# A change to a kernel

A Trainium2 kernel in raw Bass. Each change is traced through the code before it is run; then its result is given, and at the end why.

## The inputs

From the reference program:

~~~python
D_MODEL = 1024
BATCH = 1
SEQ = 256
DEPTH = 1
PLE_DIM = 256
GMLP_WIDTH = 1024
GMLP_GROUPS = 8
GMLP_CHUNK = 128
MOBA_HEADS = 8
MOBA_HEAD_DIM = 128
MOBA_WIDTH = MOBA_HEADS * MOBA_HEAD_DIM
MOBA_BLOCK = 256
MOBA_TOPK = 3
MOBA_QCHUNK = 32
REL_BUCKETS = 32
REL_MAX_DISTANCE = 1024
PEER_HEADS = 8
PEER_N_KEYS = 128
PEER_N_EXPERTS = PEER_N_KEYS * PEER_N_KEYS
PEER_TOPK = 16
PEER_KEY_DIM = 256
PEER_KEY_HALF = PEER_KEY_DIM // 2
PEER_TOK_CHUNK = 128
IN_WIDTHS = (GMLP_WIDTH, GMLP_WIDTH, MOBA_WIDTH, MOBA_WIDTH, MOBA_WIDTH, D_MODEL, D_MODEL)
IN_TOTAL = sum(IN_WIDTHS)
LN_EPS = 1e-5
NEG_INF = -1e30
_first_inputs = first_inputs
_narrow_inputs = first_inputs
DEPTH_2 = 2
N_MIXERS = 3
HEAD_DIM = 64
N_HEADS = D_MODEL // HEAD_DIM
D_FF = 4 * D_MODEL
ROPE_THETA = 10000.0
NORM_EPS = 1e-6
NEG_INF_2 = -1e30
NSA_KV_GROUPS = 4
NSA_CMP_LEN = 32
NSA_CMP_STRIDE = 16
NSA_CMP_HIDDEN = 4 * HEAD_DIM
NSA_SEL_LEN = 64
NSA_TOP_N = 16
NSA_WINDOW = 512
NSA_SEL_QBLOCK = 32
def setup_inputs(seed=0):
    out = dict(first_inputs(seed))
    for name, value in second_inputs(seed + 1).items():
        if name != "x":
            out[name + "_2"] = value
    for name, value in third_inputs(seed + 2).items():
        if name != "x":
            out[name + "_3"] = value
    return out
def setup_inputs(seed=0):
    import zlib
    import numpy as np
    out = dict(_drawn_inputs(seed))
    spreads = {}
    factors = {'norm_g_2': 8.0,
     'nsa_cmp_pos_2': 6.475,
     'fox_b_f_2': 3.433,
     'c_3': 3.462,
     'ada_w_3': 3.309,
     'ada_b_3': 8.0,
     'norm1_w_3': 8.0,
     'norm2_w_3': 8.0,
     'final_norm_w_3': 7.536,
     'm_w_in_3': 7.485,
     'm_i_bias_3': 24.396,
     'm_f_bias_3': 8.0,
     'm_conv_w_3': 8.0,
     'm_conv_b_3': 64.0,
     'm_norm_w_3': 8.0,
     'm_w_out_3': 7.55,
     'h_w_in_3': 6.355,
     'h_norm_w_3': 64.0,
     'h_w_out_3': 6.298,
     'ffn_w_gate_3': 6.019,
     'ffn_w_up_3': 5.619,
     'ffn_w_down_3': 5.657,
     'moe_router_3': 8.0,
     'moe_w_gate_3': 8.0,
     'moe_w_up_3': 7.524,
     'moe_w_down_3': 7.494}
    for name, (base, spread) in spreads.items():
        noise = np.random.default_rng([zlib.crc32(name.encode()), seed]).standard_normal(out[name].shape)
        drawn = base * np.exp(spread * noise) if base else spread * noise
        out[name] = jnp.asarray(drawn.astype(out[name].dtype))
    for name, factor in factors.items():
        out[name] = (out[name] * factor).astype(out[name].dtype)
    return out
~~~

## The kernel

This version passes the check below. Parts that the changes do not touch are left out, as marked.

~~~python
import math
from contextlib import ExitStack, contextmanager
import concourse.bass as bass
import numpy as np
from concourse import mybir
F32 = mybir.dt.float32
F32R = mybir.dt.float32r
BF16 = mybir.dt.bfloat16
U32 = mybir.dt.uint32
ALU = mybir.AluOpType
ACT = mybir.ActivationFunctionType
AX = mybir.AxisListType
P = 128
TOKENS = 256
TT = TOKENS // P
D = 1024
DK = D // P
CHUNK = 4096
RING = 4
WIDE = 512
# ... lines 21 to 25 left out
HEADS_A, HEADS_B, HEADS_C = 8, 16, 8
KEYS, TOPK, PEER_HEADS = 128, 16, 8
GROUPS, REP, HD = 4, 4, 64
N_CMP, CMP_LEN, CMP_STRIDE = 15, 32, 16
FFN_TILES, EXPERTS, EXPERT_TILES = 22, 8, 11
EXTRA = 3
SLOTS = EXPERTS + EXTRA
# ... lines 33 to 35 left out
KEPT = 16
SPAN = 16
GROUP = 8
# ... lines 39 to 90 left out
    rows = [_k_major(a["ada_w_3"][layer][:, n:n + WIDE]) for layer in range(2) for n in range(0, 6 * D, WIDE)]
# ... lines 92 to 136 left out
    gate, up, down = (a[n][0] for n in ("moe_w_gate_3", "moe_w_up_3", "moe_w_down_3"))
# ... lines 138 to 148 left out
    bias = np.concatenate([toeplitz[:, :P, :P], toeplitz[:, P:, :]], 2).transpose(1, 0, 2).reshape(P, -1)
# ... lines 150 to 191 left out
def spread(ap, axis, n):
    shape = list(ap.shape)
    return ap.unsqueeze(axis).broadcast_to(shape[:axis] + [n] + shape[axis:])
class Chain:
    def __init__(self, eng, sem):
        self.eng, self.sem, self.n = eng, sem, 0
# ... lines 198 to 204 left out
        self.rows = []
# ... lines 206 to 224 left out
        end = min(self.taken + n + RING - 1, len(self.widths))
# ... lines 226 to 246 left out
    def wait(self, eng, c, turn=None):
# ... lines 248 to 254 left out
class Parts:
    SLOTS = 4
    def __init__(self, stream, kinds, hi, lo, high_ready, split, block_used):
        self.stream, self.hi, self.lo = stream, hi, lo
# ... lines 259 to 267 left out
    def place(self, buf, b):
# ... lines 269 to 287 left out
        c, _, q = self.blocks[b]
# ... lines 289 to 302 left out
def build(nc, d, widths, offsets):
# ... lines 304 to 314 stand in the diff
        def signals(*names):
            stage[0] += 1
            sems = [nc.alloc_semaphore(f"{n}_{stage[0]}") for n in names]
# ... lines 318 to 330 left out
        eps_rms = sbuf("eps_rms", [P, 1])
# ... lines 332 to 334 left out
        ps = ctx.enter_context(nc.psum_tensor("ps", [P, 8, WIDE], F32))
        loaded = [ctx.enter_context(nc.semaphore(f"chunk_loaded_{i}")) for i in range(RING)]
        quarter_loaded = [ctx.enter_context(nc.semaphore(f"quarter_loaded_{i}")) for i in range(3)]
        used = ctx.enter_context(nc.semaphore("chunk_used"))
        row_used = ctx.enter_context(nc.semaphore("row_used"))
        gates_stored = [ctx.enter_context(nc.semaphore(f"gates_stored_{i}")) for i in range(2)]
        gates_loaded = [ctx.enter_context(nc.semaphore(f"gates_loaded_{i}")) for i in range(KEPT // GROUP)]
        stream = Stream(d["stream"], widths, ring, loaded, used, row_used)
        kept_gates = nc.dram_tensor("kept_gates", (TOKENS // SPAN, P, (KEYS - KEPT) * SPAN), F32, kind="Internal").ap()
        def col(name, n=0, rows=P):
            o = offsets["cols"][name][0] + n
            return cols[0:rows, o:o + 1]
# ... lines 347 to 350 left out
        def product_t(pe, rhs, blocks, at, ready, freed, banks=4):
# ... lines 352 to 365 left out
        def product_n(pe, lhsT, at, ready, freed, tiles=TT, k_tiles=DK):
# ... lines 367 to 380 left out
        PARTS = ("high_ready", "split", "block_used")
        def weight_parts(kinds, sems, mem):
            hi, lo = (sbuf(n, [P, Parts.SLOTS, D], F32R, mem=mem) for n in ("weight_hi", "weight_lo"))
            return Parts(stream, kinds, hi, lo, *sems)
# ... lines 385 to 391 left out
        def parts_t(pe, weights, x_parts, at, ready, freed, x_ready=None, norm=None):
# ... lines 393 to 415 left out
        def parts_n(pe, weights, x_parts, at, ready, freed, x_ready=None, halfway=None):
# ... lines 417 to 455 left out
        def bank_n(at, n=WIDE):
            return ps[:, 4 + 2 * (at % 2):6 + 2 * (at % 2), 0:n]
        ALL_T = [(n * P, P) for n in range(4)]
        def keep_warm(pe, n, bank):
            columns = ones[:].bitcast(BF16)
            for _ in range(n):
                pe.matmul(ps[:, bank, :], columns[:, 0:P], columns, start=True, stop=True, skip_group_check=True)
        def transposes(pe, src, ready, freed, blocks=DK, banks=4, first=0):
# ... lines 464 to 471 left out
        squares = sbuf("squares", [P, TT, 2])
        x_squares = sbuf("x_squares", [P, TT, 2])
# ... lines 474 to 478 left out
        x_root, y_root, first_half = moments[:, :, 0], moments[:, :, 1], spare
        rstd = sbuf("rstd", [P, TT])
# ... lines 481 to 487 left out
        def warm_root(act):
            act.activation(root_of_one[:], ones[:, 0:1], ACT.Sqrt)
        def invert(dve, root, rooted, t, inverted):
            dve.wait_ge(rooted, t + 1)
            dve.reciprocal(rstd[:, t:t + 1], root[:, t:t + 1]).then_inc(inverted, 1)
            dve.wait_ge(inverted, t + 1)
        def mean_square(act, out, of, to):
            return act.activation(out, of, ACT.Square, scale=D ** -0.5, accum_out=to)
# ... lines 496 to 518 left out
        def norm_rows(dve, z, g, b, mean_ready, rooted, inverted, weighed, normed, columns=((slice(0, D),), (slice(0, D),))):
# ... lines 520 to 550 left out
            def __init__(self, sems, xhat):
                self.rooted, self.inverted, self.scaled = sems
                self.xhat = xhat
# ... lines 554 to 719 left out
                def _(sp):
                    sp.dma_start(buf_rel[:], d["rel"]).then_inc(rel_loaded, 16)
                    sp.wait_ge(rel_loaded, 16)
# ... lines 723 to 742 left out
                def _(pool):
                    for g in range(8):
                        pool.wait_ge(mixed_read, g + 1)
                        pool.tensor_tensor(uT[:, g, :], uT[:, g, :], gate[:, g % 2, :], ALU.mult).then_inc(gated, 1)
# ... lines 747 to 775 left out
                def _(sp):
                    stream.feed(sp, 8)
# ... lines 778 to 824 left out
                def _(pool):
                    for b in range(DK):
                        pool.wait_ge(t_read, DK + b + 1)
                        pool.tensor_tensor(mT[:, b, :], mT[:, b, :], part_b[:, b, :], ALU.add).then_inc(summed, 1)
# ... lines 829 to 832 left out
                def _(sp):
                    sp.wait_ge(t_ready, 2 * DK)
                    sp.dma_start(buf_ln[:], d["ln1"]).then_inc(params_loaded, 16)
                    stream.feed(sp, 2)
# ... lines 837 to 880 left out
            def __init__(self, parts):
                self.parts = parts
            def begin(self, sems, mem):
                self.high_ready, self.ready = sems
            def turn(self, pe):
                pe.wait_ge(self.ready, 4)
            def high(self, act, b):
                act.activation(self.parts[0][:, 2 * b:2 * b + 2, :], ps[:, 4 + b, :].rearrange("p (k n) -> p k n", k=2),
                               ACT.Copy).then_inc(self.high_ready, 1)
# ... lines 890 to 894 left out
        class Attention:
            SIGNALS = ("scored", "scores_read", "biased", "exped", "probs_ready", "probs_turned", "turned_copied", "weighted", "dve_step")
            def __init__(self, n, scores, logits, values, out, fresh, gate=None):
                self.n, self.scores, self.logits, self.values, self.out = n, scores, logits, values, out
                self.fresh, self.gate = fresh, gate
                self.part = (slice(0, P), slice(P, TRI))
# ... lines 901 to 970 left out
            def tail(self, act, mixer, weights):
# ... lines 972 to 990 left out
            def fill(self, pe, place):
# ... lines 992 to 996 left out
        def attention(*parts):
            own = Attention(*parts)
            with signals(*Attention.SIGNALS) as sems, ExitStack() as mem:
# ... lines 1000 to 1002 left out
                def _(pe):
                    own.products(pe)
                @block.vector
                def _(dve):
                    own.softmax(dve)
                @block.scalar
                def _(act):
                    for i in range(own.n + 1):
                        if i < own.n:
                            own.exps(act, i)
# ... lines 1013 to 1019 stand in the diff
            turn = RING * per_chunk
            first = stream.taken
            kinds = "f" * (tiles // per_chunk) if rows is None else FORWARD_CHUNKS
            of_tiles = [n for n, of in enumerate(kinds) if of == "f"]
            n_chunks = len(kinds)
            head = 2
# ... lines 1026 to 1034 stand in the diff
                    buffer("down_hi", [P, 2, D], F32R) as down_hi, buffer("down_lo", [P, 2, D], F32R) as down_lo, \
                    ExitStack() as mem:
                x_hi, _, x_both = x_parts
                if work is None:
# ... lines 1039 to 1045 stand in the diff
                def raw(j):
                    o = j % per_chunk * size
# ... lines 1048 to 1076 left out
                def _(pe):
# ... lines 1078 to 1095 left out
                    def down(j, i=None):
# ... lines 1097 to 1099 left out
                        for t in range(TT):
# ... lines 1101 to 1110 left out
                            for c in range(2):
# ... lines 1112 to 1117 stand in the diff
                        for r in which:
# ... lines 1119 to 1121 left out
                        last.then_inc(rows_summed, 1)
# ... lines 1123 to 1127 left out
                    if norm is not None:
                        norm.turn(pe)
                    else:
                        keep_warm(pe, 8, 3)
                    up(0)
                    run(pe, step, tiles - 1)
# ... lines 1134 to 1139 stand in the diff
                        if j % per_chunk == 0:
                            stream.wait(act, first + of_tiles[j // per_chunk], i)
                        act.activation(up_hi[:, j % 2, :], raw(j)[:, 0:n_up], ACT.Copy).then_inc(up_hi_ready, 1)
                    def split_down(j, i=None):
                        if i is not None or j >= 2:
                            act.wait_ge(down_done, later(j - 1, i))
                        act.activation(down_hi[:, j % 2, :], raw(j)[:, n_up:size], ACT.Copy).then_inc(down_hi_ready, 1)
# ... lines 1147 to 1166 left out
                    run(act, step, tiles - 2)
# ... lines 1168 to 1173 stand in the diff
                        dve.wait_ge(up_hi_ready, later(j + 1, i))
                        dve.tensor_tensor(up_lo[:, j % 2, :], raw(j)[:, 0:n_up], up_hi[:, j % 2, :], ALU.subtract).then_inc(up_split, 1)
                    def split_down(j, i=None):
                        dve.wait_ge(down_hi_ready, later(j + 1, i))
                        dve.tensor_tensor(down_lo[:, j % 2, :], raw(j)[:, n_up:size], down_hi[:, j % 2, :],
                                          ALU.subtract).then_inc(down_split, 1)
                    def step(j, i=None):
# ... lines 1181 to 1183 left out
                        dve.tensor_reduce(sums[:, b:b + 1, :] if gates == 1 else sums[:, b], banks, AX.X, ALU.add).then_inc(summed, 1)
# ... lines 1185 to 1212 left out
                    def row_part(r, k):
# ... lines 1214 to 1223 left out
                        ins.then_inc(row_step if k < DK - 1 else stream.row_used, 1)
# ... lines 1225 to 1231 left out
                    run(dve, step, tiles - 2, times={"moe": EXPERTS}.get(kind, turn) // turn)
                    for j in range(tiles - 2, tiles):
                        step(j)
# ... lines 1235 to 1240 stand in the diff
            x_parts = token_parts(mem)
# ... lines 1242 to 1289 left out
                    def _(sp):
                        sp.dma_start(buf[:], d["peer"]).then_inc(params_loaded, 16)
                        stream.feed(sp, 7)
# ... lines 1293 to 1392 left out
                    def _(sp):
                        stream.feed(sp, len(SEARCH_CHUNKS))
# ... lines 1395 to 1579 left out
                def _(pe):
                    keep_warm(pe, 38, 0)
                    turn.turn(pe)
# ... lines 1583 to 1593 left out
                def _(act):
                    center(act, mean_ready, lambda t: halves(junk[:, t, :]), squared, rooted)
                    for t in range(TT):
                        square_x(act, normed, junk, t, x_squared, turn.rooted)
# ... lines 1598 to 1624 left out
                def _(sp):
                    stream.feed(sp, len(SPREAD_CHUNKS))
# ... lines 1627 to 1720 left out
        def early_down(acted_of, gates, work):
            full = work[:, 1]
            first = stream.taken
            with signals("full_ready", "high_ready", "hidden_ready", "down_done", "down_hi_ready", "down_split") as (
# ... lines 1725 to 1731 left out
                def _(sp):
                    stream.feed(sp, EARLY // 4)
# ... lines 1734 to 1756 left out
                def _(dve):
                    def scale(j):
# ... lines 1759 to 1775 left out
                def _(pe):
                    keep_warm(pe, 7, 0)
                    for j in range(EARLY):
# ... lines 1779 to 1797 left out
                                                 stop=False, skip_group_check=True)
# ... lines 1799 to 1808 stand in the diff
                    weighed_y, junk = (scratch[:, n * TT * D:(n + 1) * TT * D].rearrange("p (t n) -> p t n", t=TT) for n in range(2))
# ... lines 1810 to 1822 stand in the diff
                    invert(dve, y_root, rooted, t, inverted)
# ... lines 1824 to 1879 stand in the diff
                        turn.turn(pe)
                        pe.wait_ge(beside.repeated_read, len(beside.rows))
                        keep_warm(pe, 5, 0)
# ... lines 1883 to 1893 stand in the diff
                    for t in range(TT):
# ... lines 1895 to 1914 stand in the diff
            with ExitStack() as mix:
# ... lines 1916 to 1935 left out
                    norm = PreNorm(lambda b: col("norm_g", b), x_parts, sems[len(PARTS):], own)
                    block = own.enter_context(nc.Block())
                    @block.sync
                    def _(sp):
                        sp.dma_start(buf[:], d["nsa"]).then_inc(params_loaded, 16)
                        stream.feed(sp, 6)
                        sp.wait_ge(params_loaded, 16)
# ... lines 1943 to 2078 left out
                    def _(sp):
                        stream.feed(sp, 2)
# ... lines 2081 to 2216 left out
                def gate(i):
                    pair, r, a = of(i)
                    return branch[:].rearrange("p t (g r) a -> p t g r a", g=GROUPS)[:, :, 2 * pair:2 * pair + 2, r, 1 + a]
                attend = Attention(16, scores, logits, lambda i, g, s: v_tok[:, s, of(i)[2], 2 * of(i)[0] + g, :], out,
# ... lines 2221 to 2229 stand in the diff
                qT = sbuf("qT", [P, DK, TOKENS], mem=mix)
# ... lines 2231 to 2243 left out
                    norm = PreNorm(lambda b: col("norm_g", 2 * DK + b), x_parts, sems[len(PARTS):], own, xhat=v)
# ... lines 2245 to 2365 left out
                attend = Attention(HEADS_B // 2, scores, logits, lambda i, a, s: v[:, s, (2 * i + a) * HD:(2 * i + a) * HD + HD],
                                   lambda i, a: ps[a * HD:a * HD + HD, 4 + i // 2, i % 2 * TOKENS:i % 2 * TOKENS + TOKENS],
# ... lines 2368 to 2462 stand in the diff
                self.rows = [layer * 12 + piece * 2 + half for piece in (2, 5) for half in range(2)]
                self.gates = [gate[:, half * WIDE:half * WIDE + WIDE] for gate in gates for half in range(2)]
            def begin(self, sems):
                self.repeated, self.repeated_read = sems
# ... lines 2467 to 2476 left out
        class Modulation(GateRows):
            SIGNALS = (*GateRows.SIGNALS, "turned", "shifts_kept", "raised")
            def __init__(self, shifts, gates, gain):
                super().__init__(0, gates)
                self.shifts, self.gain = shifts, gain
            def begin(self, sems):
                super().begin(sems[:2])
                self.turned, self.shifts_kept, self.raised = sems[2:]
# ... lines 2485 to 2500 left out
            def gains(self, pool):
                o, n = offsets["cols"]["norm_w"]
                scale = self.shifts[:, :, 2:4, :].rearrange("p n a q -> p n (a q)")
# ... lines 2504 to 2509 left out
            def __init__(self, o, gate, first_w, parts):
                self.o, self.gate, self.first_w, self.parts = o, gate, first_w, parts
# ... lines 2512 to 2516 left out
            def square(self, act):
                for t in range(TT):
                    act.activation(halves(self.squares[:, t, :]), y_banks(t), ACT.Square).then_inc(self.squared, 1)
# ... lines 2520 to 2551 left out
            def root(self, act):
                act.wait_ge(self.var_ready, 1)
                act.activation(self.var[:], self.var[:], ACT.Sqrt).then_inc(self.rooted, 1)
# ... lines 2555 to 2612 left out
                def _(sp):
                    stream.feed(sp, 7)
# ... lines 2615 to 2860 left out
                def _(sp):
                    stream.feed(sp, 8)
# ... lines 2863 to 2936 left out
                def _(pool):
                    pool.wait_ge(norm.ready, DK)
                    pool.memset(k_dec[0][:, :, P:TOKENS], 0.0)
                    pool.memset(q_dec[0][:, :, 0:P], 0.0)
# ... lines 2941 to 3109 left out
        def mixture(normalise, scratch, gate):
            with signals("logits_ready", "nat_ready", "nat_high", "nat_split", "shares_ready", "exped", "assigned_ready", "ranked",
# ... lines 3112 to 3176 left out
                buf_last = chunk(tiles + 1)[:, 0:max(o + w for o, w in offsets["last"].values())]
# ... lines 3178 to 3476 left out
                def _(act):
# ... lines 3478 to 3553 left out
                    for n, (t, c, o) in enumerate(quarters):
                        act.wait_ge(x_ready, n + 1)
                        mean_square(act, gated_y[:, t, o], x[:, t, o], x_squares[:, t, c:c + 1]).then_inc(x_squared, 1)
                        if n == TT - 1:
                            act.wait_ge(x_squared, TT)
                            act.activation(first_half[:], x_squares[:, :, 0], ACT.Identity, bias=eps_rms[:]).then_inc(x_squared, 1)
                        if c == 1:
                            act.wait_ge(x_squared, n + 2)
                            act.activation(x_root[:, t:t + 1], x_squares[:, t, 1:2], ACT.Sqrt, bias=first_half[:, t:t + 1]).then_inc(x_rooted, 1)
                @block.gpsimd
                def _(pool):
# ... lines 3565 to 3568 left out
                    pool.affine_select(out=sooner, in_=sooner, compare_op=ALU.is_ge, fill=0.0, base=-1,
# ... lines 3570 to 3583 stand in the diff
            def gate(n):
                return gates[n][:]
            with ExitStack() as own:
# ... lines 3587 to 3594 stand in the diff
                add_gated(gate(2), mixer=hgrn2(own, lambda *place: norm(2, *place)))
            held[2].close()
            mixture(lambda *place: norm(3, None, *place), buf_end, gate(3))
# ... lines 3598 to 3606 left out
    arrays = {"stream": packed, "experts": _expert_tiles(a)}
    offsets = {}
    for section, parts in _param_layout(a).items():
# ... lines 3610 to 3628 left out
~~~

## The check

Each version is built for the chip and then run in the instruction-level simulator with its race detector on. The run must end, and the outputs must be finite and agree with the reference within bounds. A version can fail by a data race, a semaphore race, a deadlock, NaN or inf, wrong values, a read of memory that it has not written, or a refusal by the build. The simulator fills memory that was never written with NaN and refuses most reads of bytes that still belong to an earlier tile.

## Change 1, to the kernel above

~~~diff
--- before.py
+++ after.py
@@ -304,11 +304,11 @@
     ctx = ExitStack()
     with ctx:
         names = {}
-        def buffer(name, shape, dt=F32):
+        def buffer(name, shape, dt=F32, side=None):
             names[name] = names.get(name, 0) + 1
-            return nc.sbuf_tensor(name if names[name] == 1 else f"{name}_{names[name]}", shape, dt)
-        def sbuf(name, shape, dt=F32, mem=ctx):
-            return mem.enter_context(buffer(name, shape, dt))
+            return nc.sbuf_tensor(name if names[name] == 1 else f"{name}_{names[name]}", shape, dt, side=side)
+        def sbuf(name, shape, dt=F32, mem=ctx, side=None):
+            return mem.enter_context(buffer(name, shape, dt, side))
         stage = [0]
         former = []
         @contextmanager
@@ -1013,7 +1013,7 @@
                         if i:
                             own.keep(act, i - 1)
         def feed_forward(kind, tiles, act_func, x_parts, gates=1, starts=True, stops=True, scale_by=None, work=None,
-                         normalise=None, ahead=None, rows=None):
+                         normalise=None, ahead=None, rows=None, end=None):
             per_chunk = 2 if gates == 1 else 1
             n_up = gates * D
             size = n_up + D
@@ -1026,9 +1026,10 @@
             if rows is not None:
                 stream.rows = [first + n for n in LATE_ROWS]
             with signals("up_ready", "acted", "scaled_ready", "full_ready", "high_ready", "hidden_ready", "down_done",
-                         "up_hi_ready", "up_split", "down_hi_ready", "down_split", "ahead_loaded", "summed", "row_step", "rows_summed", *PreNorm.SIGNALS) as (
+                         "up_hi_ready", "up_split", "down_hi_ready", "down_split", "ahead_loaded", "summed", "row_step", "rows_summed", "y_first",
+                         *PreNorm.SIGNALS, *(end.signals if end else ())) as (
                     up_ready, acted, scaled_ready, full_ready, high_ready, hidden_ready, down_done,
-                    up_hi_ready, up_split, down_hi_ready, down_split, ahead_loaded, summed, row_step, rows_summed, *norm_sems), \
+                    up_hi_ready, up_split, down_hi_ready, down_split, ahead_loaded, summed, row_step, rows_summed, y_first, *more_sems), \
                     buffer("hidden_hi", [P, 2, TOKENS], F32R) as hidden_hi, \
                     buffer("hidden_lo", [P, 2, TOKENS], F32R) as hidden_lo, \
                     buffer("up_hi", [P, 2, n_up], F32R) as up_hi, buffer("up_lo", [P, 2, n_up], F32R) as up_lo, \
@@ -1039,7 +1040,14 @@
                     work = sbuf("work", [P, 2, 2, TOKENS], mem=mem)
                 act_out, full = work[:, 0], work[:, 1]
                 sums = full if gates == 1 else sbuf("sums", [P, 2, 2, TOKENS], mem=mem)
-                norm = None if normalise is None else normalise(norm_sems, mem)
+                norm = None if normalise is None else normalise(more_sems[:len(PreNorm.SIGNALS)], mem)
+                def y_made(eng, t):
+                    if t == 0:
+                        eng.wait_ge(y_first, 1)
+                    else:
+                        eng.wait_ge(down_done, tiles)
+                if end is not None:
+                    end_pe, end_act, end_dve, end_pool = end.programs(more_sems[len(PreNorm.SIGNALS):], mem, y_made)
                 block = mem.enter_context(nc.Block())
                 def later(value, i):
                     return value if i is None else i * turn + value
@@ -1112,6 +1120,8 @@
                                 o = c * WIDE
                                 last = pe.matmul(ps[:, 4 + 2 * t + c, :], hidden_lo[:, j % 2, tokens], hi[:, o:o + WIDE], start=False,
                                                  stop=(stops and i is None and j == tiles - 1), skip_group_check=True)
+                            if end is not None and t == 0 and i is None and j == tiles - 1:
+                                last.then_inc(y_first, 1)
                         last.then_inc(down_done, 1)
                     def sum_rows(which):
                         pe.wait_ge(stream.row_used, which[-1] + 1)
@@ -1134,6 +1144,8 @@
                     down(tiles - 1)
                     stream.taken += n_chunks
                     stream.pending = False
+                    if end is not None:
+                        end_pe(pe)
                 @block.scalar
                 def _(act):
                     def split_up(j, i=None):
@@ -1168,6 +1180,8 @@
                     for j in range(tiles - 2, tiles):
                         step(j)
                     warm_root(act)
+                    if end is not None:
+                        end_act(act)
                 @block.vector
                 def _(dve):
                     def split_up(j, i=None):
@@ -1235,6 +1249,10 @@
                     if rows is not None:
                         dve.wait_ge(rows_summed, (len(LATE_ROWS) + 3) // 4)
                         dve.tensor_tensor(mod[:], mod[:], ps[:, 2, :], ALU.add)
+                    if end is not None:
+                        end_dve(dve)
+                if end is not None and end_pool is not None:
+                    block.gpsimd(end_pool)
         def peer(mem):
             expert = sbuf("expert", [P, 3, TOKENS], mem=mem)
             key_no = sbuf("key_no", [P, KEYS], mem=mem)
@@ -1799,10 +1817,9 @@
                         last.then_inc(down_done, 1)
                     stream.taken += EARLY // 4
                     stream.pending = False
-        def post_norm(g, mixer=None, beside=None, attend=None, scratch=None):
+        def post_norm(g, mixer, attend, scratch=None):
             with signals("n_ready", "n_read", "squared", "rooted", "inverted", "y_weighed", "x_ready", "x_squared",
-                         *Turn.SIGNALS, *PARTS, *(mixer.SIGNALS if mixer else ()), *(beside.SIGNALS if beside else ()),
-                         *(attend.SIGNALS if attend else ())) as (
+                         *Turn.SIGNALS, *PARTS, *mixer.SIGNALS, *attend.SIGNALS) as (
                     n_ready, n_read, squared, rooted, inverted, y_weighed, x_ready, x_squared, first_rooted, first_inverted,
                     first_scaled, *sems), ExitStack() as own:
                 if scratch is not None:
@@ -1810,13 +1827,10 @@
                 else:
                     weighed_y = sbuf("weighed_y", [P, TT, D], mem=own)[:]
                     junk = sbuf("junk", [P, TT, D], mem=own)[:]
-                if mixer is not None:
-                    weights = weight_parts("nn", sems[:len(PARTS)], own)
-                    own_sems = sems[len(PARTS):]
-                    mixer.begin(own_sems[:len(mixer.SIGNALS)], own)
-                    attend.begin(own_sems[len(mixer.SIGNALS):], own)
-                if beside is not None:
-                    beside.begin(sems[len(PARTS):])
+                weights = weight_parts("nn", sems[:len(PARTS)], own)
+                own_sems = sems[len(PARTS):]
+                mixer.begin(own_sems[:len(mixer.SIGNALS)], own)
+                attend.begin(own_sems[len(mixer.SIGNALS):], own)
                 turn = Turn((first_rooted, first_inverted, first_scaled), weighed_y[:, 0, :])
                 block = own.enter_context(nc.Block())
                 def update_x(dve, t):
@@ -1824,56 +1838,66 @@
                     for o in (slice(0, D),) if t == 0 else (slice(0, WIDE), slice(WIDE, D)):
                         dve.scalar_tensor_tensor(x[:, t, o], weighed_y[:, t, o], rstd[:, t:t + 1], x[:, t, o], ALU.mult,
                                                  ALU.add).then_inc(x_ready, 1)
-                if mixer is not None:
-                    @block.sync
-                    def _(sp):
-                        stream.feed(sp, 2)
-                    @block.tensor
-                    def _(pe):
-                        attend.products(pe, attend.fill)
-                        mixer.turn(pe)
-                        parts_n(pe, weights, mixer.parts, 0, n_ready, n_read, mixer.ready)
-                        parts_by_tokens(pe, weights, mixer.parts, n_ready, n_read)
-                        turn.turn(pe)
-                        keep_warm(pe, 13, 0)
-                    @block.scalar
-                    def _(act):
-                        attend.tail(act, mixer, weights)
-                        warm_root(act)
-                        weights.high(act, 8)
-                        act.wait_ge(y_weighed, 1)
-                        for t in range(TT):
-                            mean_square(act, junk[:, t, 0:WIDE], bank_n(0)[:, t, :], squares[:, t, 0:1]).then_inc(squared, 1)
-                        act.wait_ge(squared, TT)
-                        act.activation(first_half[:], squares[:, :, 0], ACT.Identity, bias=eps_rms[:]).then_inc(squared, 1)
-                        for t in range(TT):
-                            act.wait_ge(n_ready, 2 + t)
-                            mean_square(act, junk[:, t, WIDE:], bank_n(1)[:, t, :], squares[:, t, 1:2]).then_inc(squared, 1)
-                            act.wait_ge(squared, TT + 2 + t)
-                            act.activation(y_root[:, t:t + 1], squares[:, t, 1:2], ACT.Sqrt, bias=first_half[:, t:t + 1]).then_inc(rooted, 1)
-                            square_x(act, x_ready, junk, t, x_squared, turn.rooted)
-                    @block.vector
-                    def _(dve):
-                        attend.softmax(dve)
-                        mixer.low(dve, 0)
-                        mixer.low(dve, 1)
-                        weights.low(dve, 1)
-                        mixer.low(dve, 2)
-                        weights.low(dve, 2)
-                        mixer.low(dve, 3)
-                        weights.low(dve, 8)
-                        dve.wait_ge(n_ready, 1)
-                        dve.tensor_tensor(weighed_y[:, :, 0:WIDE], bank_n(0), spread(g[:, 0:WIDE], 1, TT), ALU.mult).then_inc(y_weighed, 1)
-                        for t in range(TT):
-                            dve.wait_ge(squared, TT + 2 + t)
-                            dve.tensor_tensor(weighed_y[:, t, WIDE:], bank_n(1)[:, t, :], g[:, WIDE:], ALU.mult).then_inc(y_weighed, 1)
-                            dve.wait_ge(y_weighed, 2 + t)
-                            update_x(dve, t)
-                            if t == 0:
-                                turn.scale(dve)
-                    return
+                @block.sync
+                def _(sp):
+                    stream.feed(sp, 2)
                 @block.tensor
                 def _(pe):
+                    attend.products(pe, attend.fill)
+                    mixer.turn(pe)
+                    parts_n(pe, weights, mixer.parts, 0, n_ready, n_read, mixer.ready)
+                    parts_by_tokens(pe, weights, mixer.parts, n_ready, n_read)
+                    turn.turn(pe)
+                    keep_warm(pe, 13, 0)
+                @block.scalar
+                def _(act):
+                    attend.tail(act, mixer, weights)
+                    warm_root(act)
+                    weights.high(act, 8)
+                    act.wait_ge(y_weighed, 1)
+                    for t in range(TT):
+                        mean_square(act, junk[:, t, 0:WIDE], bank_n(0)[:, t, :], squares[:, t, 0:1]).then_inc(squared, 1)
+                    act.wait_ge(squared, TT)
+                    act.activation(first_half[:], squares[:, :, 0], ACT.Identity, bias=eps_rms[:]).then_inc(squared, 1)
+                    for t in range(TT):
+                        act.wait_ge(n_ready, 2 + t)
+                        mean_square(act, junk[:, t, WIDE:], bank_n(1)[:, t, :], squares[:, t, 1:2]).then_inc(squared, 1)
+                        act.wait_ge(squared, TT + 2 + t)
+                        act.activation(y_root[:, t:t + 1], squares[:, t, 1:2], ACT.Sqrt, bias=first_half[:, t:t + 1]).then_inc(rooted, 1)
+                        square_x(act, x_ready, junk, t, x_squared, turn.rooted)
+                @block.vector
+                def _(dve):
+                    attend.softmax(dve)
+                    mixer.low(dve, 0)
+                    mixer.low(dve, 1)
+                    weights.low(dve, 1)
+                    mixer.low(dve, 2)
+                    weights.low(dve, 2)
+                    mixer.low(dve, 3)
+                    weights.low(dve, 8)
+                    dve.wait_ge(n_ready, 1)
+                    dve.tensor_tensor(weighed_y[:, :, 0:WIDE], bank_n(0), spread(g[:, 0:WIDE], 1, TT), ALU.mult).then_inc(y_weighed, 1)
+                    for t in range(TT):
+                        dve.wait_ge(squared, TT + 2 + t)
+                        dve.tensor_tensor(weighed_y[:, t, WIDE:], bank_n(1)[:, t, :], g[:, WIDE:], ALU.mult).then_inc(y_weighed, 1)
+                        dve.wait_ge(y_weighed, 2 + t)
+                        update_x(dve, t)
+                        if t == 0:
+                            turn.scale(dve)
+        class PostNorm:
+            SIGNALS = ("squared", "rooted", "inverted", "y_weighed", "x_ready", "x_squared", *Turn.SIGNALS)
+            def __init__(self, g, beside=None):
+                self.g, self.beside = g, beside
+                self.signals = (*PostNorm.SIGNALS, *(beside.SIGNALS if beside else ()))
+            def programs(self, sems, mem, y_made):
+                g, beside = self.g, self.beside
+                squared, rooted, inverted, y_weighed, x_ready, x_squared, first_rooted, first_inverted, first_scaled, *sems = sems
+                weighed_y = sbuf("weighed_y", [P, TT, D], mem=mem)[:]
+                junk = sbuf("junk", [P, TT, D], mem=mem)[:]
+                if beside is not None:
+                    beside.begin(sems)
+                turn = Turn((first_rooted, first_inverted, first_scaled), weighed_y[:, 0, :])
+                def tensor(pe):
                     if beside is not None:
                         beside.select(pe)
                         keep_warm(pe, 12, 2)
@@ -1883,11 +1907,9 @@
                     else:
                         keep_warm(pe, 26, 0)
                         turn.turn(pe)
-                @block.scalar
-                def _(act):
+                def scalar(act):
                     for t in range(TT):
-                        if t == 1:
-                            act.wait_ge(y_weighed, 1)
+                        y_made(act, t)
                         mean_square(act, halves(junk[:, t, :]), y_banks(t), squares[:, t, 0:1]).then_inc(squared, 1)
                         act.wait_ge(squared, t + 1)
                         act.activation(y_root[:, t:t + 1], squares[:, t, 0:1], ACT.Sqrt, bias=eps_rms[:]).then_inc(rooted, 1)
@@ -1895,20 +1917,17 @@
                         if beside is not None:
                             beside.keep(act, t)
                         square_x(act, x_ready, junk, t, x_squared, turn.rooted)
-                @block.vector
-                def _(dve):
-                    for t in (1, 0):
-                        if t == 0:
-                            dve.wait_ge(squared, 1)
+                def vector(dve):
+                    for t in range(TT):
+                        y_made(dve, t)
                         dve.tensor_tensor(halves(weighed_y[:, t, :]), y_banks(t), halves(g), ALU.mult).then_inc(y_weighed, 1)
-                    dve.wait_ge(y_weighed, TT)
-                    for t in range(TT):
-                        update_x(dve, t)
+                        dve.wait_ge(y_weighed, t + 1)
+                        invert(dve, y_root, rooted, t, inverted)
+                        for o in (slice(0, D),) if t == 0 else (slice(0, WIDE), slice(WIDE, D)):
+                            dve.scalar_tensor_tensor(x[:, t, o], weighed_y[:, t, o], rstd[:, t:t + 1], x[:, t, o], ALU.mult,
+                                                     ALU.add).then_inc(x_ready, 1)
                     turn.scale(dve)
-                if beside is not None:
-                    @block.gpsimd
-                    def _(pool):
-                        beside.gains(pool)
+                return tensor, scalar, vector, None if beside is None else beside.gains
         def nsa(mem):
             buf, p = params("nsa", mem)
             x_parts = token_parts(mem)
@@ -2221,9 +2240,9 @@
                                    lambda i, g: False, gate)
                 post_norm(p["post1"], mixer=HeadsT(x_parts), attend=attend)
             feed_forward("relu2", MLP_TILES, ACT.Relu, x_parts,
-                         normalise=lambda *place: PreNorm(lambda b: col("norm_g", DK + b), x_parts, *place, whole=False))
-            post_norm(p["post2"])
-        def fox(mem, buf_end):
+                         normalise=lambda *place: PreNorm(lambda b: col("norm_g", DK + b), x_parts, *place, whole=False),
+                         end=PostNorm(p["post2"]))
+        def fox(mem, buf_end, end):
             buf, p = params("fox", mem)
             x_parts = token_parts(mem)
             with ExitStack() as mix:
@@ -2368,95 +2387,98 @@
                                    lambda i, a: i % 2 == 0)
                 post_norm(p["post1"], mixer=HeadsT(x_parts), attend=attend, scratch=key_bias[:].rearrange("p h n -> p (h n)"))
             feed_forward("relu2", MLP_TILES, ACT.Relu, x_parts,
-                         normalise=lambda *place: PreNorm(lambda b: col("norm_g", 3 * DK + b), x_parts, *place, whole=False))
-        def add_gated(gate, mixer=None, beside=None):
-            with signals("n_ready", "n_read", "y_gated", "x_ready", "x_squared", *Turn.SIGNALS, *PARTS,
-                         *(mixer.SIGNALS if mixer else ()), *(beside.SIGNALS if beside else ())) as (
+                         normalise=lambda *place: PreNorm(lambda b: col("norm_g", 3 * DK + b), x_parts, *place, whole=False),
+                         end=end())
+        def add_gated(gate, mixer):
+            with signals("n_ready", "n_read", "y_gated", "x_ready", "x_squared", *Turn.SIGNALS, *PARTS, *mixer.SIGNALS) as (
                     n_ready, n_read, y_gated, x_ready, x_squared, first_rooted, first_inverted, first_scaled,
                     *sems), ExitStack() as own:
-                if mixer is not None:
-                    weights = weight_parts("nn", sems[:len(PARTS)], own)
-                    mixer.begin(sems[len(PARTS):], own)
-                    gated_y = mixer.squares
-                else:
-                    gated_y = sbuf("gated_y", [P, TT, D], mem=own)
-                if beside is not None:
-                    beside.begin(sems[len(PARTS):])
+                weights = weight_parts("nn", sems[:len(PARTS)], own)
+                mixer.begin(sems[len(PARTS):], own)
+                gated_y = mixer.squares
                 turn = Turn((first_rooted, first_inverted, first_scaled), gated_y[:, 0, :])
                 block = own.enter_context(nc.Block())
-                if mixer is not None:
-                    @block.sync
-                    def _(sp):
-                        stream.feed(sp, 2)
-                    @block.tensor
-                    def _(pe):
-                        keep_warm(pe, 22, 0)
-                        for b in range(DK):
-                            mixer.turn(pe, b)
-                            if b >= 3 and b % 2:
-                                mixer.first_half(pe, weights, b // 2 - 1)
-                        mixer.first_half(pe, weights, DK // 2 - 1).then_inc(n_ready, 1)
-                        parts_by_tokens(pe, weights, mixer.parts, n_ready, n_read)
-                        turn.turn(pe)
-                        keep_warm(pe, 6, 0)
-                    @block.scalar
-                    def _(act):
-                        mixer.square(act)
-                        weights.high(act, 2)
-                        mixer.root(act)
-                        mixer.high(act, weights)
-                        weights.high(act, 8)
-                        o = slice(0, WIDE)
-                        for t in range(TT):
-                            act.wait_ge(x_ready, 1)
-                            mean_square(act, gated_y[:, t, o], x[:, t, o], x_squares[:, t, 0:1]).then_inc(x_squared, 1)
-                        act.wait_ge(x_squared, TT)
-                        act.activation(first_half[:], x_squares[:, :, 0], ACT.Identity, bias=eps_rms[:]).then_inc(x_squared, 1)
-                        o = slice(WIDE, D)
-                        for t in range(TT):
-                            act.wait_ge(x_ready, 2 + t)
-                            mean_square(act, gated_y[:, t, o], x[:, t, o], x_squares[:, t, 1:2]).then_inc(x_squared, 1)
-                            act.wait_ge(x_squared, TT + 2 + t)
-                            last = act.activation(x_root[:, t:t + 1], x_squares[:, t, 1:2], ACT.Sqrt, bias=first_half[:, t:t + 1])
-                            if t == 0:
-                                last.then_inc(turn.rooted, 1)
-                    @block.vector
-                    def _(dve):
-                        mixer.operands(dve, weights)
-                        o = slice(0, WIDE)
-                        dve.wait_ge(n_ready, 1)
-                        dve.tensor_tensor(gated_y[:, :, o], ps[:, 2:4, :], spread(gate[:, o], 1, TT), ALU.mult).then_inc(y_gated, 1)
-                        dve.wait_ge(y_gated, 1)
-                        dve.tensor_tensor(x[:, :, o], x[:, :, o], gated_y[:, :, o], ALU.add).then_inc(x_ready, 1)
-                        o = slice(WIDE, D)
-                        for t in range(TT):
-                            dve.wait_ge(n_ready, 2 + t)
-                            dve.tensor_tensor(gated_y[:, t, o], bank_n(1)[:, t, :], gate[:, o], ALU.mult).then_inc(y_gated, 1)
-                            dve.wait_ge(y_gated, t + 2)
-                            dve.tensor_tensor(x[:, t, o], x[:, t, o], gated_y[:, t, o], ALU.add).then_inc(x_ready, 1)
-                            if t == 0:
-                                turn.scale(dve)
-                    return
+                @block.sync
+                def _(sp):
+                    stream.feed(sp, 2)
                 @block.tensor
                 def _(pe):
+                    keep_warm(pe, 22, 0)
+                    for b in range(DK):
+                        mixer.turn(pe, b)
+                        if b >= 3 and b % 2:
+                            mixer.first_half(pe, weights, b // 2 - 1)
+                    mixer.first_half(pe, weights, DK // 2 - 1).then_inc(n_ready, 1)
+                    parts_by_tokens(pe, weights, mixer.parts, n_ready, n_read)
+                    turn.turn(pe)
+                    keep_warm(pe, 6, 0)
+                @block.scalar
+                def _(act):
+                    mixer.square(act)
+                    weights.high(act, 2)
+                    mixer.root(act)
+                    mixer.high(act, weights)
+                    weights.high(act, 8)
+                    o = slice(0, WIDE)
+                    for t in range(TT):
+                        act.wait_ge(x_ready, 1)
+                        mean_square(act, gated_y[:, t, o], x[:, t, o], x_squares[:, t, 0:1]).then_inc(x_squared, 1)
+                    act.wait_ge(x_squared, TT)
+                    act.activation(first_half[:], x_squares[:, :, 0], ACT.Identity, bias=eps_rms[:]).then_inc(x_squared, 1)
+                    o = slice(WIDE, D)
+                    for t in range(TT):
+                        act.wait_ge(x_ready, 2 + t)
+                        mean_square(act, gated_y[:, t, o], x[:, t, o], x_squares[:, t, 1:2]).then_inc(x_squared, 1)
+                        act.wait_ge(x_squared, TT + 2 + t)
+                        last = act.activation(x_root[:, t:t + 1], x_squares[:, t, 1:2], ACT.Sqrt, bias=first_half[:, t:t + 1])
+                        if t == 0:
+                            last.then_inc(turn.rooted, 1)
+                @block.vector
+                def _(dve):
+                    mixer.operands(dve, weights)
+                    o = slice(0, WIDE)
+                    dve.wait_ge(n_ready, 1)
+                    dve.tensor_tensor(gated_y[:, :, o], ps[:, 2:4, :], spread(gate[:, o], 1, TT), ALU.mult).then_inc(y_gated, 1)
+                    dve.wait_ge(y_gated, 1)
+                    dve.tensor_tensor(x[:, :, o], x[:, :, o], gated_y[:, :, o], ALU.add).then_inc(x_ready, 1)
+                    o = slice(WIDE, D)
+                    for t in range(TT):
+                        dve.wait_ge(n_ready, 2 + t)
+                        dve.tensor_tensor(gated_y[:, t, o], bank_n(1)[:, t, :], gate[:, o], ALU.mult).then_inc(y_gated, 1)
+                        dve.wait_ge(y_gated, t + 2)
+                        dve.tensor_tensor(x[:, t, o], x[:, t, o], gated_y[:, t, o], ALU.add).then_inc(x_ready, 1)
+                        if t == 0:
+                            turn.scale(dve)
+        class Gated:
+            SIGNALS = ("y_gated", "x_ready", "x_squared", *Turn.SIGNALS)
+            def __init__(self, gate, beside):
+                self.gate, self.beside = gate, beside
+                self.signals = (*Gated.SIGNALS, *beside.SIGNALS)
+            def programs(self, sems, mem, y_made):
+                gate, beside = self.gate, self.beside
+                y_gated, x_ready, x_squared, first_rooted, first_inverted, first_scaled, *sems = sems
+                gated_y = sbuf("gated_y", [P, TT, D], mem=mem)
+                beside.begin(sems)
+                turn = Turn((first_rooted, first_inverted, first_scaled), gated_y[:, 0, :])
+                def tensor(pe):
                     if beside is not None:
                         beside.select(pe)
                         keep_warm(pe, 5, 2)
                     turn.turn(pe)
-                @block.scalar
-                def _(act):
+                def scalar(act):
                     for t in range(TT):
                         if beside is not None:
                             beside.keep(act, t)
                         square_x(act, x_ready, gated_y, t, x_squared, turn.rooted)
-                @block.vector
-                def _(dve):
+                def vector(dve):
                     for t in range(TT):
+                        y_made(dve, t)
                         dve.tensor_tensor(halves(gated_y[:, t, :]), y_banks(t), halves(gate), ALU.mult).then_inc(y_gated, 1)
                         dve.wait_ge(y_gated, t + 1)
                         for o in (slice(0, D),) if t == 0 else (slice(0, WIDE), slice(WIDE, D)):
                             dve.tensor_tensor(x[:, t, o], x[:, t, o], gated_y[:, t, o], ALU.add).then_inc(x_ready, 1)
                     turn.scale(dve)
+                return tensor, scalar, vector, None
         class GateRows:
             SIGNALS = ("repeated", "repeated_read")
             def __init__(self, layer, gates):
@@ -3570,14 +3592,17 @@
                                        pattern=[[1, P]], channel_multiplier=-1).then_inc(tables_ready, 1)
         def second_and_third(mem):
             buf_end, p_end = params("end", mem)
+            shifts = gain = held = gates = None
+            def fox_end():
+                nonlocal shifts, gain, held, gates
+                shifts = sbuf("ada_shifts", [P, 4, 4, 4], mem=mem, side="right")
+                gain = sbuf("gain", [P, 4, DK], mem=mem, side="right")
+                held = [mem.enter_context(ExitStack()) for _ in range(4)]
+                gates = [sbuf("ada_gate", [P, D], mem=held[n], side="right") for n in range(4)][::-1]
+                held.reverse()
+                return PostNorm(p_end["post2"], Modulation(shifts, gates[0:2], gain))
             with ExitStack() as own:
-                fox(own, buf_end)
-            shifts = sbuf("ada_shifts", [P, 4, 4, 4], mem=mem)
-            gain = sbuf("gain", [P, 4, DK], mem=mem)
-            held = [mem.enter_context(ExitStack()) for _ in range(4)]
-            gates = [sbuf("ada_gate", [P, D], mem=held[n]) for n in range(4)][::-1]
-            held.reverse()
-            post_norm(p_end["post2"], beside=Modulation(shifts, gates[0:2], gain))
+                fox(own, buf_end, fox_end)
             def norm(n, x_parts, sems, mem, xhat=None):
                 return PreNorm(lambda b: gain[:, n, b:b + 1], x_parts, sems, mem,
                                lambda b: shifts[:, n, b // 4, b % 4:b % 4 + 1], xhat)
@@ -3587,8 +3612,8 @@
                 x_parts = token_parts(own)
                 with ExitStack() as mix:
                     add_gated(gate(0), mixer=mlstm(mix, x_parts, lambda *place: norm(0, *place)))
-                feed_forward("swiglu", FFN_TILES, ACT.Silu, x_parts, gates=2, normalise=lambda *place: norm(1, x_parts, *place))
-                add_gated(gate(1), beside=GateRows(1, gates[2:4]))
+                feed_forward("swiglu", FFN_TILES, ACT.Silu, x_parts, gates=2, normalise=lambda *place: norm(1, x_parts, *place),
+                             end=Gated(gate(1), GateRows(1, gates[2:4])))
             held[0].close()
             held[1].close()
             with ExitStack() as own:
~~~

### Trace

1. Hunks in order.
 - `buffer` and `sbuf` take `side`.
 - `feed_forward` takes `end`. It allocates `y_first` plus the end's semaphores, defines `y_made`, and calls `end.programs`.
 - `down` increments `y_first` after the t=0 matmuls of the last tile.
 - `end_pe`, `end_act`, `end_dve` and `end_pool` are appended to the engine programs.
 - `post_norm` keeps only the mixer form; `PostNorm` takes over the other form, with `weighed_y` and `junk` of [P, 2, 1024] F32 (8 KiB each per partition) and banks 4 to 7 through `y_banks`.
 - `nsa` and `fox` pass `end`.
 - `add_gated` is split the same way into `Gated`.
 - `second_and_third` builds shifts, gain and gates on `side="right"` inside `fox_end`.

2. Semaphore unpacking. Do the slices line up? `PostNorm.SIGNALS` has six names plus `Turn.SIGNALS`. `programs` unpacks six, then `first_rooted, first_inverted, first_scaled`, and the rest go to `beside.begin(sems)`. `Modulation.begin` takes `sems[:2]` and three more, which matches its five signals. `Gated` unpacks three plus three, with two left for `GateRows.begin`. In `feed_forward`, `more_sems[:len(PreNorm.SIGNALS)]` goes to the norm and the rest to the end. With `end=None` the tail is empty, and `if end is not None` guards every use. The counts agree.

3. `y_first`. Is it raised once, and after every t=0 write? The `if` stands at the level of `for c in range(2)`, inside `for t`. At t=0, c=1, `last` is the lo-times-hi matmul into bank 4+0+1 = 5. The condition `i is None and j == tiles - 1` holds only in `down(tiles - 1)`. The Trainium skill's TensorE page says matmuls complete in program order, so banks 4 and 5 are final at `y_first` = 1. The t=1 matmuls then write banks 6 and 7, which differ from those being read. At t=1 `last` takes `down_done`, a different instruction, so one matmul does not carry both increments. The wait `down_done >= tiles` matches one increment per tile, and the last of them covers banks 6 and 7.

4. PE after `down`. `beside.select(pe)` and `keep_warm(pe, 12, 2)`, or `keep_warm(pe, 26, 0)`, write low banks. Could an up result still be read there? The last `down` needs the hidden operand made from those banks, so its start follows their reads by a chain of waits. `select`'s own banks are in left-out lines. Nothing printed conflicts.

5. `Gated.vector`, t=0: `y_made(dve, 0)`, multiply from banks 4 and 5, `y_gated` 1, wait 1, add into `x`, `x_ready` 1. At t=1: `down_done`, banks 6 and 7, `y_gated` 2, wait 2, then two adds bring `x_ready` to 3. `scalar` reads no y bank: `square_x` reads `x` after `x_ready`, and `keep` reads the select result. This closes with DVE as the only reader of banks 4 to 7.

6. `PostNorm`, t=0. ACT runs `y_made(act, t)`, which is `y_first >= 1`, then `mean_square(act, halves(junk[:, t, :]), y_banks(t), ...)`. DVE runs `y_made(dve, t)`, also `y_first >= 1`, then `dve.tensor_tensor(halves(weighed_y[:, t, :]), y_banks(t), ...)`. Both read banks 4 and 5 on all 128 partitions. Is there any wait between the two? ACT waits on `squared` only after its own read. DVE waits on `y_weighed` and then, in `invert`, on `rooted` only after its own read. Neither instruction waits on the other.

7. What was removed. The old ACT had `if t == 1: act.wait_ge(y_weighed, 1)`. The old DVE ran `for t in (1, 0)` with `if t == 0: dve.wait_ge(squared, 1)`. There ACT took banks 4 and 5 while DVE took 6 and 7, and each crossed over only after the other's increment. Both cross-waits are gone. The kept mixer form still orders the same pair: ACT does `act.wait_ge(y_weighed, 1)` before reading `bank_n(0)`, and DVE does `dve.wait_ge(squared, TT + 2 + t)` before reading `bank_n(1)`.

8. Does reading against reading count? The Trainium skill's PSUM page says two engines on one bank and quadrant at once raise `PSUM_COLLISION`, reads against reads included; it measured ScalarE read with VectorE read on 20 of 20 executes, and colliding reads mostly returned wrong data. Both waits here are met by the same increment, so the overlap is close to certain when both queues are idle. ACT has only `warm_root` before it and DVE has finished its last steps, while the PE still has the whole last `down` to run.

9. t=1. ACT passes `down_done >= tiles` after `squared`, the root and `square_x(0)`. DVE passes it after `x_ready` 1. ACT may come later, but nothing orders its read of banks 6 and 7 against DVE's read. `square_x(0)` puts ACT behind `x_ready` 1, which does not follow DVE's t=1 read. The same gap is open a second time.

10. SBUF order in `PostNorm`. DVE: `y_weighed` 1, wait 1; `invert` waits `rooted` 1, then `inverted` 1; the update of `x[:, 0]` gives `x_ready` 1. At t=1 the values are 2, 2, 2 and then `x_ready` 3. `junk[:, t]` is rewritten by `square_x` after `act.wait_ge(squared, t + 1)`. `turn.scale` overwrites `weighed_y[:, 0]` after `turn.rooted`, which follows `x_ready`. The first users of `x` and `rstd` in this block are PreNorm's, many waits earlier in the chain. These close.

11. Right-side memory. `fox_end` runs before `feed_forward` and allocates shifts, gain and four gates. `gates[::-1]` and `held.reverse()` make `held[0]` the last allocated, so closing `held[0]`, then `held[1]`, pops in stack order. Fox's own left buffers close while the right ones stay, which is what a separate side requires. The total space cannot be formed, since the parameter buffers are left out. Pool's `gains` is registered through `block.gpsimd(end_pool)` with the same body as before.

12. Weighing. Semaphore values, unpacking, the `y_first` position and buffer lifetimes close. The one open fault is the unordered ACT and DVE access to banks 4 and 5, first met at the end of `nsa`'s `feed_forward`, repeated at banks 6 and 7 and again in `fox`. The remaining doubt is whether the detector reports two reads of one bank. The forecast is a PSUM bank conflict.

Verdict before the run: it fails with a data race (chance of passing: 35 in 100).

### Result

The version failed with a data race.

~~~text
PsumBankConflict: PSUM bank conflict (core 0): Activation READ(ps) and the earlier DVE READ(ps) both use PSUM bank 4, partitions 0-31, and nothing orders them: the earlier instruction is DVE instruction #1887 and engine Activation is only synchronized with DVE instructions through #1886.
Prior Instruction I-15857 : DVE TensorTensor wait:S[y_first_15]>=1 out=[dt.float32@weighed_y_2_set:[[2048, 128], [1, 1024]]] in=[dt.float32@ps_set+2048:[[4096, 128], [1, 1024]], dt.float32@params_nsa_set+1920:[[2944, 128], [1, 1024]]] op=AluOpType.mult  update:S[y_weighed_15]++1
Current Instruction I-15576 : ACT Activation wait:S[y_first_15]>=1 out=[dt.float32@junk_3_set:[[2048, 128], [1, 1024]], dt.float32@squares_set:[[4, 128], [1, 1]]] in=[dt.float32@ps_set+2048:[[4096, 128], [1, 1024]], 0, 0.03125, 0] func=ActivationFunctionType.Square  update:S[squared_15]++1
~~~

## Trying a fix

Step 6 found this: DVE's multiply into `weighed_y_2`, #1887, and ACT's Square both wait `y_first_15` >= 1 and read `ps` bank 4; ACT is synchronized only through #1886. Step 7 names the lost ordering. DVE must follow `squared` at both `t`, covering banks 6 and 7 too.

~~~diff
--- before.py
+++ after.py
@@ -1921,4 +1921,5 @@
                     for t in range(TT):
                         y_made(dve, t)
+                        dve.wait_ge(squared, t + 1)
                         dve.tensor_tensor(halves(weighed_y[:, t, :]), y_banks(t), halves(g), ALU.mult).then_inc(y_weighed, 1)
                         dve.wait_ge(y_weighed, t + 1)
~~~

Each `squared` increment completes ACT's read of the same two banks, so DVE reads them afterwards. ACT's squares and roots wait on `y_made` and on ACT's own `squared`, never on DVE, so no cycle arises; the second increment follows the first through ACT's own wait. No space is added. The remaining risk is a hidden fault in `fox` or `Gated`, likely around left-out lines such as `select` or the loading of `buf_end`; a pass is still likelier. Chance of passing: 82 in 100.

The patched version passed the check.

The run confirms that the added wait removes the reported conflict; the patched version was not run on a chip. The rule needs only that one of the two reads follow the other; that DVE be the later one is the patch's choice, not a must. It cures the fault at both values of `t`, though the `t` = 1 wait was not tested alone. DVE's multiply can no longer overlap ACT's Square on the same `t`, but may still overlap it on the other banks. Its `y_made` wait is now implied. The printed code shows no other place to mend.

## Why change 1 failed

The deciding rule is on the Trainium skill's PSUM page: two engines on one bank and quadrant at once collide, reads against reads included. Before the change, ACT and DVE started on opposite `t` and each crossed over only after the other's increment. A chip would be harmed when such reads overlap; no chip run of this kernel is shown.

The trace in hindsight. Step 6 decided it, with step 7 naming the lost waits and step 8 the rule. The result settles the doubt in step 12: the checker does report two reads of one bank. Step 9's second gap, banks 6 and 7 at t=1, is real but is not in the failing run's message; the patched version closes it with `squared` at 2. Step 9 is wrong that `square_x(0)` stands before ACT's t=1 read: the printed second `for t in range(TT):` puts `square_x` in a later loop, so ACT's t=1 read does not wait for `x_ready` 1. Step 4 rested on left-out lines for the banks of `select`, and step 11 left the total space unformed; the patched version, which keeps those lines, passed in the simulator.

To carry over. Whenever two of PE, ACT and DVE access one PSUM bank in the same 32-partition quadrant, reading or writing, check that waits order one access after the other. When code is moved or merged, list the cross-waits that the move deleted.
